# A change to a kernel

A Trainium2 kernel in Tile for eight cores. Each change is traced through the code before it is run; then its result is given, and at the end why.

## The inputs

From the reference program:

~~~python
D_MODEL = 1024
BATCH = 1
SEQ = 512
DEPTH = 2
MEM_LEN = 256
RET_HEADS = 4
RET_DK = 64
RET_DV = 128
RET_CHUNK = 256
MOBA_HEADS = 4
MOBA_DH = 64
MOBA_BLOCK = 256
MOBA_TOPK = 3
MOBA_QCHUNK = 32
MEM_HEADS = 4
MEM_DH = 64
N_GROUPS = 4
EXPERTS_PER_GROUP = 4
N_EXPERTS = N_GROUPS * EXPERTS_PER_GROUP
TOPK_IN_GROUP = 2
EXPERT_FF = 512
EPS = 1e-6
PAD_MULT = 256
RET_QK = RET_HEADS * RET_DK
RET_V = RET_HEADS * RET_DV
MOBA_W = MOBA_HEADS * MOBA_DH
MEM_W = MEM_HEADS * MEM_DH
D_MIX = RET_V + MOBA_W + MEM_W
IN_SPLITS = [RET_QK, RET_QK, RET_V, RET_V, MOBA_W, MOBA_W, MOBA_W, MEM_W]
D_IN = sum(IN_SPLITS)
SPLIT_POINTS = [int(v) for v in np.cumsum(IN_SPLITS)[:-1]]
kernel_name = "hymba_retention_moba_memory_hmoe"
_drawn_inputs = setup_float32
def setup_float32(seed: int = 0) -> dict:
    key = jax.random.key(0)
    ks = jax.random.split(key, 24)
    f32 = jnp.float32
    def nrm(k, shape, fan_in):
        return jax.random.normal(k, shape, f32) * (fan_in ** -0.5)
    def gain(k, shape):
        return 1.0 + 0.02 * jax.random.normal(k, shape, f32)
    return {
        "x": jax.random.normal(ks[0], (BATCH, SEQ, D_MODEL), f32),
        "mem": jax.random.normal(ks[1], (BATCH, MEM_LEN, D_MODEL), f32),
        "norm1_g": gain(ks[2], (DEPTH, D_MODEL)),
        "w_in": nrm(ks[3], (DEPTH, D_MODEL, D_IN), D_MODEL),
        "ret_norm_g": gain(ks[4], (DEPTH, RET_HEADS, RET_DV)),
        "moba_qn_g": gain(ks[5], (DEPTH, MOBA_DH)),
        "moba_kn_g": gain(ks[6], (DEPTH, MOBA_DH)),
        "mem_norm_g": gain(ks[7], (DEPTH, D_MODEL)),
        "w_mem_kv": nrm(ks[8], (DEPTH, D_MODEL, 2 * MEM_W), D_MODEL),
        "mem_qn_g": gain(ks[9], (DEPTH, MEM_DH)),
        "mem_kn_g": gain(ks[10], (DEPTH, MEM_DH)),
        "w_out": nrm(ks[11], (DEPTH, D_MIX, D_MODEL), D_MIX),
        "norm2_g": gain(ks[12], (DEPTH, D_MODEL)),
        "w_router_grp": nrm(ks[13], (DEPTH, D_MODEL, N_GROUPS), D_MODEL),
        "b_router_grp": 0.01 * jax.random.normal(ks[14], (DEPTH, N_GROUPS), f32),
        "w_router_exp": nrm(ks[15], (DEPTH, D_MODEL, N_EXPERTS), D_MODEL),
        "b_router_exp": 0.01 * jax.random.normal(ks[16], (DEPTH, N_EXPERTS), f32),
        "w_exp_gate": nrm(ks[17], (DEPTH, N_EXPERTS, D_MODEL, EXPERT_FF), D_MODEL),
        "w_exp_up": nrm(ks[18], (DEPTH, N_EXPERTS, D_MODEL, EXPERT_FF), D_MODEL),
        "w_exp_down": nrm(ks[19], (DEPTH, N_EXPERTS, EXPERT_FF, D_MODEL), EXPERT_FF),
    }
def setup_float32(seed=0):
    import zlib
    import numpy as np
    out = dict(_drawn_inputs(seed))
    spreads = {}
    factors = {'moba_qn_g': 4.79,
     'moba_kn_g': 4.806,
     'mem_norm_g': 5.296,
     'mem_qn_g': 7.809,
     'mem_kn_g': 8.0,
     'b_router_exp': 3.018,
     'ret_norm_g': 2.91}
    for name, (base, spread) in spreads.items():
        noise = np.random.default_rng([zlib.crc32(name.encode()), seed]).standard_normal(out[name].shape)
        drawn = base * np.exp(spread * noise) if base else spread * noise
        out[name] = __import__('jax').numpy.asarray(drawn.astype(out[name].dtype))
    for name, factor in factors.items():
        out[name] = (out[name] * factor).astype(out[name].dtype)
    return out
def setup_inputs():
    return {k: jnp.asarray(v).astype(jnp.bfloat16) for k, v in setup_float32(0).items()}
~~~

## The kernel

This version passes the check below. Parts that the changes do not touch are left out, as marked.

~~~python
import numpy as np
import ml_dtypes
import concourse.bass as bass
from concourse import mybir
BF = mybir.dt.bfloat16
F16 = mybir.dt.float16
F32 = mybir.dt.float32
I32 = mybir.dt.int32
A = mybir.AluOpType
AF = mybir.ActivationFunctionType
AX = mybir.AxisListType
G8 = [list(range(8))]
EPS = 1e-6
C = 96
ROUNDS = -(-512 // C)
def input_shard_spec():
    ex = (None, ("core_a", "core_b", "hbm"), None, None)
    return {
        "w_out": (None, None, "hbm"),
        "w_router_grp": (None, "hbm", None),
        "w_router_exp": (None, "hbm", None),
        "w_exp_gate": ex,
        "w_exp_up": ex,
        "w_exp_down": ex,
    }
def _tables():
    half = 32
    inv = 1.0 / (10000.0 ** np.linspace(0.0, 1.0, half, dtype=np.float64))
    ang = np.arange(512)[:, None] * inv[None, :]
    cos, sin = np.cos(ang).T, np.sin(ang).T
# ... lines 31 to 53 left out
def kernel(tc, ins, outs):
    nc = tc.nc
    V, S, T, P, SY = nc.vector, nc.scalar, nc.tensor, nc.gpsimd, nc.sync
# ... lines 57 to 62 left out
    es = contextlib.ExitStack()
    es2 = contextlib.ExitStack()
    cp = es.enter_context(tc.sbuf_pool(name="cp", bufs=1))
    wp = es.enter_context(tc.sbuf_pool(name="wp", bufs=1))
    ap_ = es.enter_context(tc.sbuf_pool(name="ap", bufs=1))
    pp = es.enter_context(tc.psum_pool(name="pp", bufs=6))
    pd = es.enter_context(tc.psum_pool(name="pd", bufs=2))
    over = [False]
    def ps(dt=F32):
        if over[0]:
            return pd.tile([128, 512 if dt == F32 else 1024], dt, tag="pd", name="pdt")
        return pp.tile([128, 512 if dt == F32 else 1024], dt, tag="ps", name="pst")
    TAGS = {"hT0": "bigA", "hT1": "bigA", "xa0": "bigA", "xa1": "bigA", "fa": "bigA", "yx0": "bigA", "yx1": "bigA",
            "x_sb": "bigB", "ys0": "bigB", "ys1": "bigB",
            "x_own0": "xres", "x_own1": "xres", "xm0": "xres", "xm1": "xres",
            "y0": "y", "y1": "y", "yr0": "yr", "yr1": "yr", "xg0": "xg", "xg1": "xg", "xh": "xg", "xhT": "xgT", "fo": "xg",
            "xgT0": "xgT", "xgT1": "xgT", "ksq": "m3", "kn": "m10",
            "sqj": "sqj", "sqj2": "m13", "PT": "m8", "hth0": "m12", "hth1": "m13", "tg": "m7",
            "Pm": "m2"}
    BUFS = {"bigA": 2, "xres": 2}
    def sb(shape, dt, name, pool=None, **k):
        if pool is None and name in TAGS:
            k["tag"] = TAGS[name]
            if k["tag"] in BUFS and BUFS[k["tag"]] > 1:
                k["bufs"] = BUFS[k["tag"]]
        return (pool or ap_).tile(shape, dt, name=name, **k)
    def dep(later, earlier, sync=True):
        tc.add_manual_dep(later.ins, earlier.ins.name,
                          mybir.DependencyInfo(mybir.DependencyClass.Sync if sync else mybir.DependencyClass.NoSync,
                                               mybir.DependencyReason.DATA), reason="order")
    cid = sb([128, 128], BF, "cid", cp)
    S.dma_start(out=cid[:], in_=dr["cb"][:, 0, :])
    vrow = sb([8, 128], BF, "vrow", cp)
    S.dma_start(out=vrow[:], in_=ins["norm1_g"][0].rearrange("(k p) -> k p", p=128))
    x_sb = sb([128, 4, 1024], BF, "x_sb")
    xv = ins["x"][0].rearrange("(i p) d -> p i d", p=128)
    for i in range(4):
        SY.dma_start(out=x_sb[:, i, :], in_=xv[:, i, :])
    vrow3 = sb([16, 128], BF, "vrow3", cp)
    S.dma_start(out=vrow3[:], in_=ins["mem_norm_g"][:, :].rearrange("l (k p) -> (l k) p", p=128))
    vrow2 = sb([32, 128], BF, "vrow2", cp)
    V.memset(vrow2[:], 0.0)
    P.dma_start(out=vrow2[16:18, :], in_=ins["ret_norm_g"][:, bass.ds(hd, 1), :].rearrange("l o p -> (l o) p"))
    P.dma_start(out=vrow2[18:20, 0:64], in_=ins["moba_qn_g"][:, :])
    P.dma_start(out=vrow2[20:22, 0:64], in_=ins["moba_kn_g"][:, :])
    P.dma_start(out=vrow2[22:26, :], in_=ins["norm1_g"][1, bass.ds((pid % 2) * 512, 512)].rearrange("(k p) -> k p", p=128))
    vrow4 = sb([24, 128], BF, "vrow4", cp)
    gkb = sb([128, 2, 2, 64], BF, "gkb", cp)
    P.dma_start(out=gkb[:, :, 0, :], in_=ins["mem_qn_g"][:, :].unsqueeze(0).to_broadcast([128, 2, 64]))
    P.dma_start(out=gkb[:, :, 1, :], in_=ins["mem_kn_g"][:, :].unsqueeze(0).to_broadcast([128, 2, 64]))
    P.dma_start(out=vrow4[0:16, :], in_=ins["norm2_g"][:, :].rearrange("l (k p) -> (l k) p", p=128))
    for l in range(2):
        P.dma_start(out=vrow4[16 + 4 * l:20 + 4 * l, :], in_=ins["norm2_g"][l, bass.ds((pid % 2) * 512, 512)].rearrange("(k p) -> k p", p=128))
    wi = [sb([128, 8, 384], BF, "wi0", wp, tag="wi"), None]
    q4 = pid // 4
    hq = hd * q4
    COLS = ((0, 64, hd * 64 + q4 * 1536), (64, 64, hd * 64 + q4 * 1536 + 256),
            (128, 64, hd * 128 + q4 * 1792 - hq * 64 + 512), (192, 64, hd * 128 + q4 * 1472 - hq * 64 + 576),
            (256, 128, hd * 128 + 1024))
    def load_win(l, part=range(5), gate=None):
        wv = ins["w_in"][l].rearrange("(k p) n -> p k n", p=128)
        for a in part:
            c0, n, off = COLS[a]
            off = nc.s_assert_within(SY.snap(off), 0, 2560 - n, skip_runtime_bounds_check_because="pid < 8 bounds every column offset")
            d = SY.dma_start(out=wi[l][:, :, c0:c0 + n], in_=wv[:, :, bass.ds(off, n)])
            if gate is not None:
                dep(d, gate)
    load_win(0, range(4))
    wm = [sb([128, 8, 128], BF, f"wm{l}", wp) for l in range(2)]
    def load_wm(l):
        v = ins["w_mem_kv"][l].rearrange("(k p) n -> p k n", p=128)
        SY.dma_start(out=wm[l][:, :, 0:64], in_=v[:, :, bass.ds(hd * 64, 64)])
        SY.dma_start(out=wm[l][:, :, 64:128], in_=v[:, :, bass.ds(hd * 64 + 256, 64)])
    c16 = sb([128, 2, 128], F16, "c16", cp)
    mem_sb = sb([128, 2, 1024], BF, "mem_sb", tag="yo")
    SY.dma_start(out=mem_sb[:], in_=ins["mem"][0].rearrange("(i p) d -> p i d", p=128))
    load_wm(0)
    SY.dma_start(out=c16[:], in_=dr["c16"][:])
    rot = sb([128, 2, 512], F16, "rot", cp)
    SY.dma_start(out=rot[:], in_=dr["rot"][:])
    load_win(0, (4,))
    cb = sb([128, 2, 128], BF, "cb", cp)
    SY.dma_start(out=cb[:], in_=dr["cb"][:, 1:3, :])
    tri, mS = cb[:, 0, :], cb[:, 1, :]
    identb = cid[:]
    perm16, ident16 = c16[:, 0, :], c16[:, 1, :]
    dec = sb([128, 512], F32, "dec", cp)
    SY.dma_start(out=dec[:], in_=dr["dec"][bass.ds(hd, 1)].rearrange("o p f -> (o p) f"))
    load_wm(1)
    xo_bf = sb([128, 512], BF, "xo_bf")
    SY.dma_start(out=xo_bf[:], in_=ins["x"][0, bass.ds((pid // 2) * 128, 128), bass.ds((pid % 2) * 512, 512)])
    wo = [sb([128, 8, 512], BF, "wo0", wp, tag="wo"), None]
    wr = [sb([128, 4, 20], BF, f"wr{l}", cp) for l in range(2)]
    bb = [sb([128, 20], BF, f"bb{l}", cp) for l in range(2)]
    io = sb([128, C], F16, "io", cp)
    wg = [sb([128, 2, 8, 512], BF, f"wg{l}", wp) for l in range(2)]
    wu = [sb([128, 2, 8, 512], BF, f"wu{l}", wp) for l in range(2)]
    wd = [sb([128, 2, 4, 1024], BF, "wd0", wp, tag="wd"), None]
    def load_wout(l, gate=None):
        w = ins["w_out"][l]
        for d in (SY.dma_start(out=wo[l][:, 0:4, :], in_=w[0:512, :].rearrange("(k p) n -> p k n", p=128)),
                  SY.dma_start(out=wo[l][0:64, 4:8, :], in_=w[512:768, :].rearrange("(k p) n -> p k n", p=64)),
                  SY.dma_start(out=wo[l][64:128, 4:8, :], in_=w[768:1024, :].rearrange("(k p) n -> p k n", p=64))):
            if gate is not None:
                dep(d, gate)
    def load_moe(l, part, gate=None):
        e, kind = part
        t, n = {"g": (wg, "w_exp_gate"), "u": (wu, "w_exp_up"), "d": (wd, "w_exp_down")}[kind]
        d = SY.dma_start(out=t[l][:, e], in_=ins[n][l, e].rearrange("(k p) n -> p k n", p=128))
        if gate is not None:
            dep(d, gate)
    load_wout(0)
    for l in range(2):
        SY.dma_start(out=wr[l][:, :, 0:4], in_=ins["w_router_grp"][l].rearrange("(k p) n -> p k n", p=128))
        SY.dma_start(out=wr[l][:, :, 4:20], in_=ins["w_router_exp"][l].rearrange("(k p) n -> p k n", p=128))
        SY.dma_start(out=bb[l][:, 0:4], in_=ins["b_router_grp"][l:l + 1, :].to_broadcast([128, 4]))
        SY.dma_start(out=bb[l][:, 4:20], in_=ins["b_router_exp"][l:l + 1, :].to_broadcast([128, 16]))
        if l == 0:
            SY.dma_start(out=io[:], in_=dr["io"][:])
            for part in ((0, "g"), (0, "u"), (1, "g")):
                load_moe(0, part)
    eps = sb([128, 1], F32, "eps", cp)
    V.memset(eps[:], EPS)
    ones_16 = sb([128, 128], F16, "ones_16", cp)
    V.memset(ones_16[:], 1.0)
    onesb_t = sb([128, 128], BF, "onesb", cp)
    V.memset(onesb_t[:], 1.0)
    onesb = onesb_t[:]
    wrm = sb([128, 512], F16, "wrm", cp)
    V.memset(wrm[:], 1.0)
    def warm(n, lhs=None, p=None):
        p = ps() if p is None else p
        m = None
        for _ in range(n):
            m = T.matmul(p[:], lhsT=(ones_16[:] if lhs is None else lhs), rhs=wrm[:], start=True, stop=True)
        return m
    jk = sb([128, 1], F32, "jk", cp)
    S.activation(jk[:], eps[:], AF.Exp)
    warm(7)
    pv = ps(BF)
    T.transpose(pv[:, 0:8], vrow[:, :], identb[0:8, 0:8])
    vec = sb([128, 8], F32, "vec", cp)
    V.tensor_copy(vec[:], pv[:, 0:8])
    vecm = sb([128, 16], F32, "vecm", cp)
    vec2 = sb([128, 32], F32, "vec2", cp)
    vec4 = sb([128, 24], F32, "vec4", cp)
    def rcol_from(ss, n, name):
        sd = sb([128, n], F32, name + "_sd")
        S.activation(sd[:], ss, AF.Sqrt, bias=eps[:], scale=1.0 / 1024)
        r = sb([128, n], F32, name)
        V.reciprocal(r[:], sd[:])
        return r
    def newton_steps(out, t, a, iters):
        r = [lambda: V.tensor_scalar(out=a.bitcast(I32), in0=t.bitcast(I32), scalar1=1, scalar2=None, op0=A.arith_shift_right),
             lambda: V.tensor_scalar(out=out.bitcast(I32), in0=a.bitcast(I32), scalar1=-1, scalar2=0x5F3759DF, op0=A.mult, op1=A.add)]
        for _ in range(iters):
            r += [lambda: V.tensor_tensor(out=a, in0=out, in1=out, op=A.mult),
                  lambda: V.scalar_tensor_tensor(out=a, in0=a, scalar=-0.5, in1=t, op0=A.mult, op1=A.mult),
                  lambda: V.scalar_tensor_tensor(out=out, in0=a, scalar=1.5, in1=out, op0=A.add, op1=A.mult)]
        return r
    def newton(out, t, a, iters):
        for f in newton_steps(out, t, a, iters):
            f()
    def weave(*lists):
        lists = [list(x) for x in lists]
        while any(lists):
            for x in lists:
                if x:
                    x.pop(0)()
    hT0 = sb([128, 4, 2, 4, 128], F16, "hT0")
    ss0 = sb([128, 4], F32, "ss0")
    sqj = sb([128, 1024], BF, "sqj")
    sqj2 = sb([128, 1024], BF, "sqj2")
    S.activation(sqj[:], x_sb[:, 0, :], AF.Square, accum_out=ss0[:, 0:1])
    for c in range(2):
        for k2 in range(4):
            pt = ps(BF)
            for a in range(2):
                for i in range(2):
                    k = 2 * k2 + a
                    T.transpose(pt[:, (2 * a + i) * 128:(2 * a + i + 1) * 128], x_sb[:, 2 * c + i, k * 128:(k + 1) * 128], identb)
            for a in range(2):
                k = 2 * k2 + a
                dst = hT0[:, 2 * c:2 * c + 2, k // 4, k % 4, :]
                src = pt[:, a * 256:(a + 1) * 256].rearrange("p (i t) -> p i t", i=2)
                if k2 % 2 == 0:
                    evl = V.tensor_scalar(out=dst, in0=src, scalar1=vec[:, k:k + 1], scalar2=None, op0=A.mult)
                else:
                    eva = S.activation(dst, src, AF.Copy, scale=vec[:, k:k + 1])
        if c == 0:
            warm(3)
    sq3 = V.tensor_tensor_reduce(out=sqj2[:], in0=x_sb[:, 3, :], in1=x_sb[:, 3, :], scale=1.0, scalar=0.0,
                                 op0=A.mult, op1=A.add, accum_out=ss0[:, 3:4])
    dep(sq3, evl, False)
    for i in (1, 2):
        sqa = S.activation(sqj[:], x_sb[:, i, :], AF.Square, accum_out=ss0[:, i:i + 1])
        dep(sqa, eva, False)
    rc0 = sb([128, 4], F32, "rc0")
    rt0 = sb([128, 4], F32, "rc0_t")
    ra0 = sb([128, 4], F32, "rc0_a")
    rcs = [lambda: V.tensor_scalar(out=rt0[:], in0=ss0[:], scalar1=1.0 / 1024, scalar2=EPS, op0=A.mult, op1=A.add)]
    rcs += newton_steps(rc0[:], rt0[:], ra0[:], 2)
    ev0 = sb([128, 4], F32, "ev0")
    V.tensor_scalar(out=ev0[:], in0=ss0[:], scalar1=EPS / 1024, scalar2=EPS * EPS, op0=A.mult, op1=A.add)
    pv2 = ps(BF)
    T.transpose(pv2[:, 32:48], vrow3[:, :], identb[0:16, 0:16])
    T.transpose(pv2[:, 0:32], vrow2[:, :], identb[0:32, 0:32])
    gk_ = V.tensor_copy(vecm[:], pv2[:, 32:48])
    dep(gk_, evl, False)
    gk_ = V.tensor_copy(vec2[:], pv2[:, 0:32])
    dep(gk_, evl, False)
    V.tensor_scalar(out=vec2[:, 16:18], in0=vec2[:, 16:18], scalar1=0.5, scalar2=None, op0=A.mult)
    vk = sb([128, 2], F32, "vk", cp)
    gk_ = V.scalar_tensor_tensor(out=vk[:], in0=vec2[:, 18:20], scalar=0.125, in1=vec2[:, 20:22], op0=A.mult, op1=A.mult)
# ... lines 277 to 294 left out
        def rest():
            (P if l else V).tensor_tensor(out=whi[:, :, 64:128], in0=wm[l][:, :, 64:128], in1=gb, op=A.mult)
# ... lines 297 to 312 left out
    def mem_sq():
        ssm = sb([128, 2], F32, "ssm")
        for i in range(2):
            S.activation(sqj[:], mem_sb[:, i, :], AF.Square, accum_out=ssm[:, i:i + 1])
        nt = sb([128, 2], F32, "nwt2")
        na = sb([128, 2], F32, "nwa2")
        return [lambda: V.tensor_scalar(out=nt[:], in0=ssm[:], scalar1=1.0 / 1024, scalar2=EPS, op0=A.mult, op1=A.add),
                lambda: V.tensor_scalar(out=evm[:], in0=nt[:], scalar1=EPS, scalar2=None, op0=A.mult)
                ] + newton_steps(rcm[:], nt[:], na[:], 2)
    def mem_kv_mm(l):
        pk = ps()
        for i in range(2):
            for k in range(8):
                mt = memT[:, k, i * 128:(i + 1) * 128]
                T.matmul(pk[:, i * 128:(i + 1) * 128], lhsT=mt, rhs=whl[l][:, k, 0:128], start=(k == 0), stop=False)
                T.matmul(pk[:, i * 128:i * 128 + 64], lhsT=mt, rhs=whl[l][:, k, 128:192], start=False, stop=(k == 7))
        return pk[:, 0:256].rearrange("p (i c) -> p i c", i=2)
# ... lines 330 to 341 left out
        def vals_():
            for i in range(2):
                S.activation(vm[:, i, 0:64], pkv[:, i, 64:128], AF.Copy, scale=rcm[:, i:i + 1])
        ch = [lambda: V.scalar_tensor_tensor(out=nt[:], in0=sk[:], scalar=1.0 / 64, in1=evm[:], op0=A.mult, op1=A.add)]
        ch += newton_steps(rk[:], nt[:], na[:], 2)
        def mul(dst, i):
            return lambda: V.scalar_tensor_tensor(out=dst[:, i], in0=pkv[:, i, 0:64], scalar=rk[:, i:i + 1], in1=gkm[:, l, :],
                                                  op0=A.mult, op1=A.mult)
# ... lines 350 to 352 left out
    def mem_kT(hl2):
        pt = ps(F16)
        for i in range(2):
            T.transpose(pt[:, i * 128:(i + 1) * 128], hl2[:, i].rearrange("p a b -> p (a b)"), ident16)
        kt = sb([128, 256], F16, "kT2", tag="kT2")
        V.tensor_copy(kt[:], pt[:, 0:256])
        return kt
    x_own = xo_bf
    def hk(hT, k):
        return hT[:, :, k // 4, k % 4, :]
    def hl(hT, k, i):
        return hT[:, i, k // 4, k % 4, :]
    KA, KB = (0, 1, 4, 5), (2, 3, 6, 7)
    def dup(y, lo, hi):
        return y[lo:hi, :, 0, :], y[lo:hi, :, 1, :]
    def f4(a):
        return a.rearrange("p (j t) -> p j t", j=4)
    def bc3(r, n):
        return r.unsqueeze(2).to_broadcast([r.shape[0], r.shape[1], n])
    def finish(yt, y, gain):
        for h in range(2):
# ... lines 374 to 378 left out
            if h == 0:
                if gain is None:
                    V.tensor_copy(d, src)
                else:
                    V.tensor_scalar(out=d, in0=src, scalar1=gain, scalar2=None, op0=A.mult)
            else:
                S.activation(d, src, AF.Copy, scale=1.0 if gain is None else gain)
    def mix_ret(l, hT, rc, y):
        w = wi[l]
# ... lines 388 to 397 left out
        def vg(c0, ks=range(8), p=None):
            if p is None:
                p = pd.tile([128, 512], F32, tag="pd", name="pdt")
            for i in range(4):
                for k in ks:
                    T.matmul(p[:, i * 128:(i + 1) * 128], lhsT=hl(hT, k, i), rhs=w[:, k, c0:c0 + 128], start=(k == 0 and i == 0),
                             stop=(k == 7 and i == 3))
            return p
        def qk(ks):
            for k in ks:
                T.matmul(pqk[:], lhsT=w[:, k, 0:128], rhs=hk(hT, k), start=(k == 0), stop=(k == 7))
        if l:
# ... lines 410 to 465 left out
    def mix_soft(l, hT, rc, ev, y):
# ... lines 467 to 490 left out
        def proj(c, ks=range(8)):
            if len(pj) == c:
                p = pd.tile([128, 512], F32, tag="pd", name="pdt")
                pj.append(p[:].rearrange("p (i s) -> p i s", i=2))
            for i in range(2):
                for k in ks:
                    T.matmul(pj[c][:, i, :], lhsT=hl(hT, k, 2 * c + i), rhs=w[:, k, 0:256], start=(k == 0 and i == 0), stop=(k == 7 and i == 1))
        def raw(c):
            cs = slice(2 * c, 2 * c + 2)
            p = pj[c]
            q_ = S.activation(sqs[:, cs, :], p[:, :, 0:192], AF.Square)
            S.copy(nr[:, cs, 0, :], p[:, :, 0:64])
            S.copy(nr[:, cs, 1:3, :], p[:, :, 128:192].unsqueeze(2).to_broadcast([128, 2, 2, 64]))
            return q_
        def norms(c):
            cs = slice(2 * c, 2 * c + 2)
            p = pj[c]
            return [lambda: V.tensor_reduce(out=nt[:, cs, :], in_=sqs[:, cs, :].rearrange("p i (h d) -> p i h d", h=3), axis=AX.X, op=A.add),
                    lambda: V.scalar_tensor_tensor(out=nt[:, cs, :], in0=nt[:, cs, :], scalar=1.0 / 64, in1=bc3(ev[:, cs], 3),
                                                   op0=A.mult, op1=A.add)
                    ] + newton_steps(fac[:, cs, :], nt[:, cs, :], na[:, cs, :], 2) + [
                lambda: V.tensor_tensor(out=nr[:, cs, 3, :], in0=p[:, :, 64:128], in1=bc3(fac[:, cs, 1], 64), op=A.mult)]
        def vals(c):
            for i in range(2):
                g = 2 * c + i
                S.activation(va[:, g, 0:64], pj[c][:, i, 192:256], AF.Copy, scale=rc[:, g:g + 1])
        def qTr(c):
            p1 = ps(F16)
            for i in range(2):
                T.transpose(p1[0:64, i * 128:(i + 1) * 128], nr[:, 2 * c + i, 0, :], ident16)
            S.copy(qT[:, 256 * c:256 * c + 256], p1[0:64, 0:256])
        def cqT(c):
            p1 = ps(F16)
            for i in range(2):
                T.transpose(p1[:, i * 128:(i + 1) * 128], nr[:, 2 * c + i, 1:3, :].rearrange("p a b -> p (a b)"), ident16)
            S.copy(cq[:, 256 * c:256 * c + 256], p1[:, 0:256])
        def kTr(c):
            p1 = pd.tile([128, 1024], F16, tag="pd", name="pdt") if l else ps(F16)
            for i in range(2):
                T.transpose(p1[0:64, i * 128:(i + 1) * 128], nr[:, 2 * c + i, 3, :], ident16)
            S.activation(kT[:, 256 * c:256 * c + 256], p1[0:64, 0:256], AF.Copy, scale=vk[0:64, l:l + 1])
        def mem_mm(h, n=0):
            p = ps()
            warm(n, p=p)
            for a in range(2):
                i = 2 * h + a
                T.matmul(p[:, a * 256:(a + 1) * 256], lhsT=cq[:, i * 128:(i + 1) * 128], rhs=kT2[:], start=True, stop=True)
            rs = slice(2 * h, 2 * h + 2)
            def exps():
                for a in range(2):
                    i = 2 * h + a
                    S.activation(pM[:, 2 * i:2 * i + 2, :].rearrange("p a b -> p (a b)"), p[:, a * 256:(a + 1) * 256], AF.Exp,
                                 bias=nb[:, i, 1:2], scale=fac[:, i, 2:3])
# ... lines 544 to 553 left out
            def exps():
                S.activation(pS[:, b0:b0 + i + 1, :].rearrange("p a b -> p (a b)"), p[:, 0:n], AF.Exp, bias=nb[:, i, 0:1],
                             scale=fac[:, i, 0:1])
# ... lines 557 to 559 left out
        def mobaT(lo, hi):
            p = ps(F16)
            for b in range(lo, hi):
                T.transpose(p[:, (b - lo) * 128:(b - lo + 1) * 128], pS[:, b, :], ident16)
            V.tensor_copy(tS[:, lo:hi, :].rearrange("p a b -> p (a b)"), p[:, 0:(hi - lo) * 128])
        def memTr(h):
            p = ps(F16)
            for b in range(4):
                T.transpose(p[:, b * 128:(b + 1) * 128], pM[:, 4 * h + b, :], ident16)
            d = tM[:, 4 * h:4 * h + 4, :].rearrange("p a b -> p (a b)")
            if h == 0 or l:
                V.tensor_copy(d, p[:, 0:512])
            else:
                S.copy(d, p[:, 0:512])
        def mobaPV():
            po = ps()
            for i in range(4):
                for kb in range(i + 1):
                    T.matmul(po[:, i * 66:(i + 1) * 66], lhsT=tS[:, i * (i + 1) // 2 + kb, :], rhs=va[:, kb, :], start=(kb == 0), stop=(kb == i))
            pov = po[:, 0:264].rearrange("p (i s) -> p i s", i=4)
            V.reciprocal(den[:, :, 0], pov[:, :, 64])
            V.tensor_tensor(out=yt[:, :, 0:64], in0=pov[:, :, 0:64], in1=bc3(den[:, :, 0], 64), op=A.mult)
        def memPV():
            pom = ps()
            for i in range(4):
                for kb in range(2):
                    T.matmul(pom[:, i * 66:(i + 1) * 66], lhsT=tM[:, 2 * i + kb, :], rhs=vm[:, kb, :], start=(kb == 0), stop=(kb == 1))
            pov = pom[:, 0:264].rearrange("p (i s) -> p i s", i=4)
            V.reciprocal(den[:, :, 1], pov[:, :, 64])
            V.tensor_tensor(out=yt[:, :, 64:128], in0=pov[:, :, 0:64], in1=bc3(den[:, :, 1], 64), op=A.mult)
# ... lines 590 to 629 left out
            x3()
            memTr(0)
            memTr(1)
            mobaT(0, 6)
            memPV()
            mobaT(6, 10)
            mobaPV()
            finish(yt, y, None)
        else:
            wv = mem_w(0)
            ev_ = mem_T()
            n0 = norms(0)
            weave(ev_[0:1], n0[0:1], ev_[1:], [wv])
            mn = mem_sq()
            proj(1)
            qTr(0)
            cqT(0)
            weave(n0[1:6])
            weave(n0[6:], mn, rcs)
            raw(1)
            n1 = norms(1)
            weave(n1[0:1])
            pkv = mem_kv_mm(0)
            hl2, vm, ch, vm_ = mem_kv_fin(0, pkv)
            kTr(0)
            vm_()
            qTr(1)
            cqT(1)
            mem_w(1)()
            ra, xa_ = moba_mm(0)
            rb, xb_ = moba_mm(1)
            warm(6)
            weave(n1[1:5], ch[0:4])
            weave(n1[5:], ch[4:9], ra + rb)
            xa_()
            xb_()
            kTr(1)
            weave(ch[9:])
            vals(0)
            vals(1)
            r2_, x2 = moba_mm(2)
            kT2 = mem_kT(hl2)
            r3, x3 = moba_mm(3)
            r0, x0 = mem_mm(0)
            r1, x1 = mem_mm(1)
            weave(r2_)
            x2()
            weave(r3)
            x3()
            weave(r0)
            x0()
            weave(r1)
            x1()
            mobaT(0, 6)
            mobaT(6, 10)
            memTr(0)
            memTr(1)
            mobaPV()
            memPV()
            finish(yt, y, None)
    rc, ev, hT = rc0, ev0, hT0
    for l in range(2):
        y = sb([128, 4, 2, 128], F16, f"y{l}")
        with tc.If(pid < 4) as cmp:
            mix_ret(l, hT, rc, y)
        with cmp.Else():
            with tc.manual_schedule(engines={mybir.EngineType.PE, mybir.EngineType.Activation, mybir.EngineType.DVE, mybir.EngineType.Pool}):
                mix_soft(l, hT, rc, ev, y)
        yr = sb([128, 8, 128], F16, f"yr{l}")
        with tc.collective(replica_groups=G8, shared_outs=[yr[:]], sems=1) as cc:
            inc = cc.remote_dma_broadcast_einops(yr[:], y[:].rearrange("p j b t -> p (j b) t"), remote_sem=cc.sems[0],
                                                 rearrange="R p S t -> S p R t")
            if l == 0:
                pv4 = ps(BF)
                T.transpose(pv4[:, 0:24], vrow4[:, :], identb[0:24, 0:24])
                V.tensor_copy(vec4[:], pv4[:, 0:24])
                pkv = mem_kv_mm(1)
                kvs = sb([128, 2, 128], F32, "kvs", cp)
                S.copy(kvs[:], pkv)
                mst["hl2"], mst["vm"], ch_, vm_ = mem_kv_fin(1, kvs[:])
                vm_()
            else:
                warm(3)
            cc.wait_inc(cc.sems[0], inc, acquire=[yr[:]])
        yo32 = sb([128, 1024], F32, f"yo{l}", tag="yo")
        P.memset(yo32[:], 0.0)
        yo = yo32[:].bitcast(F16).rearrange("p (k f) -> p k f", k=8)
        yoA = memT[:].bitcast(F16)
        P.memset(memT[:].rearrange("p k f -> p (k f)").bitcast(F32), 0.0)
        xm = sb([128, 512], F32, f"xm{l}")
        xg = sb([128, 512], F16, f"xg{l}")
        xgT = sb([128, 4, 128], F16, f"xgT{l}")
        sq2 = sb([128, 2], F32, f"sq2{l}")
        for h in range(2):
            cs = slice(h * 256, h * 256 + 256)
            po = ps()
            for k in range(8):
                m = T.matmul(po[:, 0:256], lhsT=yr[:, k, :], rhs=wo[l][:, k, cs], start=(k == 0), stop=(k == 7))
                if k == 0 and h == 0:
                    e2 = m
            V.tensor_tensor(out=xg[:, cs], in0=po[:, 0:256], in1=x_own[:, cs], op=A.add)
            V.tensor_tensor(out=xm[:, cs], in0=po[:, 0:256], in1=x_own[:, cs], op=A.add)
            S.activation(sqj[:, 0:256], xm[:, cs], AF.Square, accum_out=sq2[:, h:h + 1])
        if l:
            wd[1] = sb([128, 2, 4, 1024], BF, "wd1", wp, tag="wd")
            load_moe(1, (0, "d"), e2)
        st = sb([128, 24], F32, f"st{l}")
        V.memset(st[:, 21:24], 0.0)
        for h in range(2):
            ptx = ps(F16)
            for kk in range(2):
                T.transpose(ptx[:, kk * 128:(kk + 1) * 128], xg[:, (2 * h + kk) * 128:(2 * h + kk + 1) * 128], ident16)
            g = 16 + 4 * l + 2 * h
            S.activation(xgT[:, 2 * h, :], ptx[:, 0:128], AF.Copy, scale=vec4[:, g:g + 1])
            V.tensor_scalar(out=xgT[:, 2 * h + 1, :], in0=ptx[:, 128:256], scalar1=vec4[:, g + 1:g + 2], scalar2=None, op0=A.mult)
        V.tensor_tensor(out=st[:, 20:21], in0=sq2[:, 0:1], in1=sq2[:, 1:2], op=A.add)
        pl = ps()
        for kk in range(4):
            T.matmul(pl[:, 0:20], lhsT=xgT[:, kk, :], rhs=wr[l][:, kk, :], start=(kk == 0), stop=(kk == 3))
        V.tensor_copy(st[:, 0:20], pl[:, 0:20])
        xa = sb([128, 8, 512], F16, f"xa{l}")
        sa = sb([128, 8, 24], F32, f"sa{l}")
        with tc.collective(replica_groups=G8, shared_outs=[xa[:], sa[:]], sems=2) as cc:
            inc2 = cc.remote_dma_broadcast_einops(sa[:], st[:], remote_sem=cc.sems[1], repeat="R p f -> S p R f")
            inc = cc.remote_dma_broadcast_einops(xa[:], xg[:], remote_sem=cc.sems[0], repeat="R p f -> S p R f")
            cc.wait_inc(cc.sems[1], inc2, acquire=[sa[:]])
            cc.wait_inc(cc.sems[0], inc, acquire=[xa[:]])
        ms = es2.enter_context(tc.manual_schedule(engines={mybir.EngineType.PE, mybir.EngineType.Activation, mybir.EngineType.DVE}))
        wm_ = warm(14, xgT[:, 0, :])
        sm = sb([128, 4, 24], F32, f"sm{l}")
        sav = sa[:].rearrange("p (j b) f -> p j b f", b=2)
        e3 = V.tensor_tensor(out=sm[:], in0=sav[:, :, 0, :], in1=sav[:, :, 1, :], op=A.add)
        r2 = rcol_from(sm[:, :, 20], 4, f"r2_{l}")
        lg = sb([128, 4, 20], F32, f"lg{l}")
        V.tensor_tensor(out=lg[:], in0=sm[:, :, 0:20], in1=r2[:].unsqueeze(2).to_broadcast([128, 4, 20]), op=A.mult)
        V.tensor_tensor(out=lg[:], in0=lg[:], in1=bb[l][:].unsqueeze(1).to_broadcast([128, 4, 20]), op=A.add)
        if l == 0:
            for part in ((1, "u"), (0, "d"), (1, "d")):
                load_moe(0, part, e3)
            wi[1] = sb([128, 8, 384], BF, "wi1", wp, tag="wi")
            load_win(1, gate=e3)
        else:
            load_moe(1, (1, "d"), e3)
        gmax = sb([128, 4], F32, f"gmax{l}")
        em = sb([128, 4, 4], F32, f"em{l}")
        emv, myv = lg[:, :, bass.ds((pid // 2) * 4 + 4, 4)], lg[:, :, bass.ds(pid * 2 + 4, 2)]
        my = sb([128, 4, 2], F32, f"my{l}")
        V.tensor_reduce(out=gmax[:], in_=lg[:, :, 0:4], axis=AX.X, op=A.max)
        cmp_ = sb([128, 4, 2, 4], F32, f"cmp{l}")
        V.tensor_tensor(out=cmp_[:], in0=emv.unsqueeze(2).to_broadcast([128, 4, 2, 4]),
                        in1=myv.unsqueeze(3).to_broadcast([128, 4, 2, 4]), op=A.is_gt)
        sg_ = sb([128, 4], F32, f"selg{l}")
        V.tensor_tensor(out=sg_[:].unsqueeze(2), in0=lg[:, :, bass.ds(pid // 2, 1)], in1=gmax[:].unsqueeze(2), op=A.is_ge)
        above = sb([128, 4, 2], F32, f"above{l}")
        V.tensor_reduce(out=above[:], in_=cmp_[:], axis=AX.X, op=A.add)
        selb = sb([128, 8], BF, f"selb{l}")
        sel = selb[:].rearrange("p (a b) -> p a b", b=2)
        V.scalar_tensor_tensor(out=sel, in0=above[:], scalar=1.5, in1=sg_[:].unsqueeze(2).to_broadcast([128, 4, 2]),
                               op0=A.is_lt, op1=A.mult)
        pp_ = ps()
        T.matmul(pp_[:, 0:8], lhsT=tri, rhs=selb[:], start=True, stop=False)
        for i in range(3):
            n = 3 - i
            T.matmul(pp_[:, 2 * (i + 1):8].rearrange("p (a b) -> p a b", b=2), lhsT=onesb,
                     rhs=selb[:, 2 * i:2 * i + 2].unsqueeze(1).to_broadcast([128, n, 2]), start=False, stop=(i == 2))
        pc = ps()
        for i in range(4):
            T.matmul(pc[0:1, 0:2], lhsT=onesb[:, 0:1], rhs=selb[:, 2 * i:2 * i + 2], start=(i == 0), stop=(i == 3))
        warm(5)
        posm = sb([128, 4, 2], F32, f"posm{l}")
        V.scalar_tensor_tensor(out=posm[:].rearrange("p a b -> p (a b)"), in0=pp_[:, 0:8], scalar=1.0,
                               in1=selb[:], op0=A.add, op1=A.mult)
        def build(r):
            Pm = sb([128, 4, 2, C], F16, f"Pm{l}", tag="m2")
            iot = io
            if r:
                iot = sb([128, C], F16, "iot", tag="iot")
                V.tensor_scalar(out=iot[:], in0=io[:], scalar1=float(r * C), scalar2=None, op0=A.add)
            for i in range(4):
                for e in range(2):
                    b_ = (P if i == 3 and r == 0 else V).tensor_scalar(out=Pm[:, i, e, :], in0=iot[:], scalar1=posm[:, i, e:e + 1],
                                                                       scalar2=r2[:, i:i + 1], op0=A.is_equal, op1=A.mult)
                    if i == 3:
                        last = b_
                    else:
                        lastv = b_
            return Pm, last, lastv
        Pm0, pml, pmv = build(0)
        cnt = sb([1, 1], F32, f"cnt{l}")
        V.tensor_reduce(out=cnt[:], in_=pc[0:1, 0:2], axis=AX.X, op=A.max)
        cnti = sb([1, 1], I32, f"cnti{l}")
        V.tensor_copy(cnti[:], cnt[:])
        m1 = sb([128, 4], F32, f"eta{l}")
        V.tensor_copy(em[:], emv)
        V.tensor_copy(my[:], myv)
        late = V.tensor_reduce(out=m1[:], in_=em[:], axis=AX.X, op=A.max)
        eq = sb([128, 4, 4], F32, f"eq{l}")
        V.tensor_tensor(out=eq[:], in0=em[:], in1=m1[:].unsqueeze(2).to_broadcast([128, 4, 4]), op=A.is_equal)
        V.scalar_tensor_tensor(out=eq[:], in0=eq[:], scalar=-1e30, in1=em[:], op0=A.mult, op1=A.add)
        m2 = sb([128, 4], F32, f"etb{l}")
        V.tensor_reduce(out=m2[:], in_=eq[:], axis=AX.X, op=A.max)
        ex = sb([128, 4, 7], F32, f"ex{l}")
        late = V.tensor_tensor(out=ex[:, :, 0:4], in0=lg[:, :, 0:4], in1=gmax[:].unsqueeze(2).to_broadcast([128, 4, 4]), op=A.subtract)
        V.tensor_tensor(out=ex[:, :, 4:5], in0=m2[:].unsqueeze(2), in1=m1[:].unsqueeze(2), op=A.subtract)
        V.tensor_tensor(out=ex[:, :, 5:7], in0=my[:], in1=m1[:].unsqueeze(2).to_broadcast([128, 4, 2]), op=A.subtract)
        S.activation(ex[:], ex[:], AF.Exp)
        ysb = sb([128, 2, 8, 256], F16, f"ys{l}")
        ys = [ysb[:, h] for h in range(2)]
        def gather(Pm):
            tg = sb([128, 8, 2, C], F16, "tg", tag="tg")
            for k2 in range(4):
                p = ps()
                for a in range(2):
                    k = 2 * k2 + a
                    for i in range(4):
                        T.matmul(p[:, a * 2 * C:(a + 1) * 2 * C], lhsT=xa[:, 2 * i + k // 4, (k % 4) * 128:(k % 4 + 1) * 128],
                                 rhs=Pm[:, i].rearrange("p e c -> p (e c)"), start=(i == 0), stop=(i == 3))
                if k2 != 1:
                    V.tensor_tensor(out=tg[:, 2 * k2:2 * k2 + 2].rearrange("p a e c -> p a (e c)"), in0=p[:, 0:4 * C].rearrange("p (a s) -> p a s", a=2),
                                    in1=vec4[:, 8 * l + 2 * k2:8 * l + 2 * k2 + 2].unsqueeze(2).to_broadcast([128, 2, 2 * C]), op=A.mult)
                else:
                    for a in range(2):
                        k = 2 * k2 + a
                        S.activation(tg[:, k].rearrange("p e c -> p (e c)"), p[:, a * 2 * C:(a + 1) * 2 * C], AF.Copy,
                                     scale=vec4[:, 8 * l + k:8 * l + k + 1])
            return tg
        def slots(Pm, sfx):
            pw = ps()
            for e in range(2):
                for i in range(4):
                    T.matmul(pw[0:C, e:e + 1], lhsT=Pm[:, i, e, :], rhs=wtb[:, i, e:e + 1], start=(i == 0), stop=(i == 3))
            ws = sb([C, 2], F32, "ws", tag="ws" + sfx)
            V.tensor_scalar(out=ws[:], in0=pw[0:C, 0:2], scalar1=0.5, scalar2=None, op0=A.mult)
            return ws
        def slotT(Pm, sfx):
            ptp = ps(F16)
            for e in range(2):
                for i in range(4):
                    T.transpose(ptp[0:C, (e * 4 + i) * 128:(e * 4 + i + 1) * 128], Pm[:, i, e, :], ident16)
            PT = sb([C, 2, 4, 128], F16, "PTs", tag="m9" if sfx else "PT")
            S.copy(PT[:, 0].rearrange("p b c -> p (b c)"), ptp[0:C, 0:512])
            V.tensor_copy(PT[:, 1].rearrange("p b c -> p (b c)"), ptp[0:C, 512:1024])
            return PT
        def gate_up(tg, e, sfx):
            pg_, pu = ps(), ps()
            for f in range(4):
                for k in range(8):
                    T.matmul(pg_[:, f * C:(f + 1) * C], lhsT=wg[l][:, e, k, f * 128:(f + 1) * 128], rhs=tg[:, k, e, :], start=(k == 0), stop=(k == 7))
# ... lines 878 to 886 left out
        def down_mm(hid, e, h):
            p = ps()
            for f in range(4):
                T.matmul(p[0:C, :], lhsT=hid[:, f, :], rhs=wd[l][:, e, f, :].rearrange("p (b g c) -> p g b c", b=2, g=2)[:, h],
                         start=(f == 0), stop=(f == 3))
            return p
        def down_ev(p, e, ws, sfx=""):
            ye = sb([C, 512], F16, f"yeh{e}", tag=("m6", "m11")[e]) if sfx else sb([C, 512], F16, f"yeh{e}", tag=f"yeh{e}", bufs=2)
            if e == 0:
                S.activation(ye[:], p[0:C, :], AF.Copy, scale=ws[:, e:e + 1])
            else:
                V.tensor_scalar(out=ye[:], in0=p[0:C, :], scalar1=ws[:, e:e + 1], scalar2=None, op0=A.mult)
            return ye
        def half_rows(t, i):
            return t[:, 2 * i:2 * i + 2, :].rearrange("p b f -> p (b f)")
        def pre_mm(extra):
            r = {}
            for i in (2,):
                r[i] = ps()
                T.matmul(r[i][:], lhsT=ident16, rhs=half_rows(extra, i), start=True, stop=False)
            return r
        def scatter(yv, PT, dst, extra=None, pre=None):
            for i in range(4):
                pre_i = pre is not None and i in pre
                p = pre[i] if pre_i else ps()
                d = half_rows(dst, i)
                for e in range(2):
                    T.matmul(p[:], lhsT=PT[:, e, i, :], rhs=yv[e][:], start=(e == 0 and not pre_i), stop=(e == 1))
                if pre_i:
                    S.copy(d, p[:])
                else:
                    V.tensor_tensor(out=d, in0=p[:], in1=d if extra is None else half_rows(extra, i), op=A.add)
        tg0 = gather(Pm0)
        gs = sb([128, 4], F32, f"gsum{l}")
# ... lines 921 to 929 left out
        wtb = sb([128, 4, 2], BF, f"wtb{l}")
        V.tensor_tensor(out=wtb[:], in0=wt[:], in1=sel, op=A.mult)
        if l == 0:
            weave(ch_)
        nreg = nc.values_load(cnti[0:1, 0:1], min_val=0, max_val=512)
        h0 = gate_up(tg0, 0, "")
        ws0 = slots(Pm0, "")
        PT0 = slotT(Pm0, "")
        h1 = gate_up(tg0, 1, "")
        yxb = sb([128, 2, 8, 256], F16, f"yx{l}")
        yx = [yxb[:, h] for h in range(2)]
        p0 = [down_mm(h0, 0, h) for h in range(2)]
        p1 = [down_mm(h1, 1, h) for h in range(2)]
        y0_ = [down_ev(p0[h], 0, ws0) for h in range(2)]
        with tc.If(nreg > C, label=f"ov{l}"):
            over[0] = True
            for r in range(1, ROUNDS):
                Pr, _, _ = build(r)
                tr = gather(Pr)
                hr = [gate_up(tr, e, "r") for e in range(2)]
                wr_, PTr = slots(Pr, "r"), slotT(Pr, "r")
                for h, dst in ((0, yoA), (1, yo)):
                    scatter([down_ev(down_mm(hr[e], e, h), e, wr_, "r") for e in range(2)], PTr, dst)
        over[0] = False
        pre0 = pre_mm(yoA)
        y1_ = [down_ev(p1[h], 1, ws0) for h in range(2)]
        scatter([y0_[0], y1_[0]], PT0, ys[0], yoA, pre0)
        ye1 = [y0_[1], y1_[1]]
        if l == 0:
            xmh = sb([128, 512], F16, "xmh", tag="m3")
            xml = sb([128, 512], F16, "xml", tag="m1")
            late = P.tensor_copy(xmh[:], xm[:])
            dep(late, pml, False)
            P.tensor_tensor(out=xml[:], in0=xm[:], in1=xmh[:], op=A.subtract)
            x_own = sb([128, 512], F32, "x_own1")
            s1 = sb([128, 2], F32, "s1")
            xhT = sb([128, 512], F16, "xhT")
            hT = sb([128, 4, 2, 4, 128], F16, "hT1")
            sa1 = sb([128, 8, 2], F32, "sx1")
            shared = [hT[:], sa1[:]]
            hTv = hT[:].rearrange("p i b k t -> p (i b) (k t)")
        else:
            fo = sb([128, 512], BF, "fo")
            fab = sb([128, 2, 8, 256], BF, "fa")
            shared = [fab[:]]
        def reduce_T(h):
            for fb in range(2):
                p = ps()
                fs = slice(fb * 128, fb * 128 + 128)
                xs = slice(h * 256 + fb * 128, h * 256 + fb * 128 + 128)
                T.matmul(p[:, fs], lhsT=xmh[:, xs], rhs=ident16, start=True, stop=False)
                T.matmul(p[:, fs], lhsT=xml[:, xs], rhs=ident16, start=False, stop=False)
                for k in range(8):
                    T.matmul(p[:, fs], lhsT=yx[h][:, k, fs], rhs=ident16, start=False, stop=(k == 7))
                g = vec2[:, 22 + 2 * h + fb:23 + 2 * h + fb]
                if fb == 0:
                    V.tensor_scalar(out=xhT[:, xs], in0=p[:, fs], scalar1=g, scalar2=None, op0=A.mult)
                else:
                    S.activation(xhT[:, xs], p[:, fs], AF.Copy, scale=g)
        def reduce_half(h, w_):
            p = ps()
            for k in range(8):
                m = T.matmul(p[:, 0:256], lhsT=ident16, rhs=yx[h][:, k, :], start=(k == 0), stop=(k == 7))
                if k == 0 and w_ is not None:
                    dep(m, w_, False)
            cs = slice(h * 256, h * 256 + 256)
            if l == 0:
                V.tensor_tensor(out=x_own[:, cs], in0=p[:, 0:256], in1=xm[:, cs], op=A.add)
                S.activation(sqj[:, 0:256], x_own[:, cs], AF.Square, accum_out=s1[:, h:h + 1])
            else:
                V.tensor_tensor(out=fo[:, cs], in0=p[:, 0:256], in1=xm[:, cs], op=A.add)
        with tc.collective(replica_groups=G8, shared_outs=[yx[0], yx[1]] + shared, sems=5 - l) as cc:
            inc = cc.remote_dma_broadcast_einops(yx[0], ys[0], remote_sem=cc.sems[0], rearrange="R p S f -> S p R f")
            scatter(ye1, PT0, ys[1], yo, pre_mm(yo))
            inc2 = cc.remote_dma_broadcast_einops(yx[1], ys[1], remote_sem=cc.sems[1], rearrange="R p S f -> S p R f")
            es2.close()
            cc.wait_inc(cc.sems[0], inc, acquire=[yx[0]])
            wm_ = None
            incs = []
            for h in range(2):
                if h:
                    wm_ = warm(1, ys[1][:, 7, 0:128])
                    cc.wait_inc(cc.sems[1], inc2, acquire=[yx[1]])
                hs = slice(h * 256, h * 256 + 256)
                if l == 0:
                    reduce_T(h)
                    incs.append(cc.remote_dma_broadcast_einops(hTv[:, :, hs], xhT[:, hs], remote_sem=cc.sems[2 + h], repeat="R p f -> S p R f"))
                    reduce_half(h, wm_)
                else:
                    reduce_half(h, wm_)
                    incs.append(cc.remote_dma_broadcast_einops(fab[:, h], fo[:, hs], remote_sem=cc.sems[2 + h], repeat="R p f -> S p R f"))
            if l == 0:
                inc3 = cc.remote_dma_broadcast_einops(sa1[:], s1[:], remote_sem=cc.sems[4], repeat="R p f -> S p R f")
            for h in range(2):
                hs = slice(h * 256, h * 256 + 256)
                cc.wait_inc(cc.sems[2 + h], incs[h], acquire=[hTv[:, :, hs] if l == 0 else fab[:, h]])
            if l == 0:
                cc.wait_inc(cc.sems[4], inc3, acquire=[sa1[:]])
        if l == 0:
            ss1 = sb([128, 4], F32, "ss1")
            e1 = V.tensor_reduce(out=ss1[:], in_=sa1[:].rearrange("p (j b) o -> p j (b o)", b=2), axis=AX.X, op=A.add)
            for part in ((0, "g"), (0, "u"), (1, "g")):
                load_moe(1, part, e1)
            wo[1] = sb([128, 8, 512], BF, "wo1", wp, tag="wo")
            load_wout(1, e1)
            load_moe(1, (1, "u"), e1)
            rc = sb([128, 4], F32, "rc1")
            rct = sb([128, 4], F32, "rct")
            rca = sb([128, 4], F32, "rca")
            V.tensor_scalar(out=rct[:], in0=ss1[:], scalar1=1.0 / 1024, scalar2=EPS, op0=A.mult, op1=A.add)
            newton(rc[:], rct[:], rca[:], 2)
            ev = sb([128, 4], F32, "ev1")
            V.tensor_scalar(out=ev[:], in0=ss1[:], scalar1=EPS / 1024, scalar2=EPS * EPS, op0=A.mult, op1=A.add)
        else:
            ov = out[0].rearrange("(j p) (b g f) -> p j b g f", p=128, b=2, g=2)
            for h in range(2):
                fv = fab[:, h].rearrange("p (j b) f -> p j b f", b=2)
                for b in range(2):
                    (SY if b == 0 else S).dma_start(out=ov[:, :, b, h], in_=fv[:, :, b])
    es.close()
~~~

## The check

Each version is built for the chip and then run in the instruction-level simulator with its race detector on. The run must end, and the outputs must be finite and agree with the reference within bounds. A version can fail by a data race, a semaphore race, a deadlock, NaN or inf, wrong values, a read of memory that it has not written, or a refusal by the build. The simulator fills memory that was never written with NaN and refuses most reads of bytes that still belong to an earlier tile. Tile gives a tile its slot at its first write; tiles of one tag take their slots in the order in which the code first writes them, while other ready work may be reordered; a deadlock over slots is found when the kernel is built.

## Change 1, to the kernel above

~~~diff
--- before.py
+++ after.py
@@ -165,10 +165,11 @@
                   SY.dma_start(out=wo[l][64:128, 4:8, :], in_=w[768:1024, :].rearrange("(k p) n -> p k n", p=64))):
             if gate is not None:
                 dep(d, gate)
-    def load_moe(l, part, gate=None):
+    def load_moe(l, part, gate=None, half=None):
         e, kind = part
         t, n = {"g": (wg, "w_exp_gate"), "u": (wu, "w_exp_up"), "d": (wd, "w_exp_down")}[kind]
-        d = SY.dma_start(out=t[l][:, e], in_=ins[n][l, e].rearrange("(k p) n -> p k n", p=128))
+        ks = slice(0, t[l].shape[2]) if half is None else slice(4 * half, 4 * half + 4)
+        d = SY.dma_start(out=t[l][:, e, ks], in_=ins[n][l, e].rearrange("(k p) n -> p k n", p=128)[:, ks])
         if gate is not None:
             dep(d, gate)
     load_wout(0)
@@ -732,7 +733,7 @@
             S.activation(sqj[:, 0:256], xm[:, cs], AF.Square, accum_out=sq2[:, h:h + 1])
         if l:
             wd[1] = sb([128, 2, 4, 1024], BF, "wd1", wp, tag="wd")
-            load_moe(1, (0, "d"), e2)
+            load_moe(1, (1, "u"), e2, 0)
         st = sb([128, 24], F32, f"st{l}")
         V.memset(st[:, 21:24], 0.0)
         for h in range(2):
@@ -769,6 +770,8 @@
             wi[1] = sb([128, 8, 384], BF, "wi1", wp, tag="wi")
             load_win(1, gate=e3)
         else:
+            load_moe(1, (1, "u"), e3, 1)
+            load_moe(1, (0, "d"), e3)
             load_moe(1, (1, "d"), e3)
         gmax = sb([128, 4], F32, f"gmax{l}")
         em = sb([128, 4, 4], F32, f"em{l}")
@@ -1032,7 +1035,6 @@
                 load_moe(1, part, e1)
             wo[1] = sb([128, 8, 512], BF, "wo1", wp, tag="wo")
             load_wout(1, e1)
-            load_moe(1, (1, "u"), e1)
             rc = sb([128, 4], F32, "rc1")
             rct = sb([128, 4], F32, "rct")
             rca = sb([128, 4], F32, "rca")
~~~

### Trace

1. Hunks in order.
 - `load_moe` gains `half`, a slice `ks`, and indexes both sides of the DMA with it. All callers are touched.
 - Layer 1, after the `po` loop: the e2-gated load of `(0, "d")` becomes the e2-gated first half of `(1, "u")`.
 - Layer 1, after `e3`: adds the second half of `(1, "u")` and all of `(0, "d")`, ahead of the kept `(1, "d")`.
 - End of layer 0: the e1-gated `(1, "u")` load is removed.
 - Tiles touched: `wu1`, and `wd1` of tag `wd`. No PSUM bank, hand-made semaphore or collective changes.

2. Do old callers still move the same bytes? With `half=None`, `ks = slice(0, t[l].shape[2])`. `wg` and `wu` are `[128, 2, 8, 512]`, so `ks` is 0:8. The source of 1024 rows viewed as `(k p) n` with p=128 also has k = 8. `wd` is `[128, 2, 4, 1024]`, so `ks` is 0:4, and 512 source rows give k = 4. Every full call covers the same region as before. `t[l]` is indexed one line earlier than the DMA; is it ever None there? `wd[1]` is set to a tile before any `load_moe(1, (., "d"))`, and the calls at the end of layer 0 use only `wg` and `wu`, which hold both layers.

3. Are the half calls bound correctly? `load_moe(1, (1, "u"), e2, 0)` passes gate=e2 and half=0. The test is `half is None`, so 0 does not fall into the full branch: `slice(0, 4)`. The second call gives `slice(4, 8)`. Destinations are `wu[1][:, 1, 0:4]` and `wu[1][:, 1, 4:8]`, each [128, 4, 512]. The sources are k 0..3 and k 4..7, also [128, 4, 512]. The union is all 8 k-blocks and the two are disjoint, so the two DMAs in flight name no common byte. Partition dim stays 128 in dim 0, and the last dim is a contiguous 1024-byte run, about 4 runs per partition and far from 65,535 descriptors per engine. Both sides are bf16, so no cast on the SP queue.

4. Does every read of layer-1 expert 1 up weights follow its writes? The reader is `gate_up(tg0, 1, "")`, and `gate_up(tr, e, "r")` in the overflow block. Part of `gate_up` is left out, but both calls stand after `gather(Pm0)`, later in the code than both loads. The removed e1 load was the only former writer of `wu[1][:, 1]`; the two halves replace it under the same tile. Tile tracks read-after-write against each DMA, so PE waits for both completions. No reader of `wu[1]` lies between the old place and the new ones: the mixing and routing of layer 1 use `wi`, `wo`, `wr`.

5. Does `wu1` keep its slot? Its tag is its own name, and its first write is still `(0, "u")` gated by e1. Nothing new is allocated, so no space sum is needed.

6. Tag `wd`, one slot: `wd0` was last read by `down_mm` of layer 0, before `y1_` and in the overflow block. `wd1` was first written after e2; it is now first written after e3. Could the later first write close a cycle? The slot waits on layer-0 matmuls, all issued before layer 1. The e3 gate waits on the `sa` collective, whose send needs `st` from `pl`, with no use of `wd1`. Readers of `wd1` are `down_mm` calls after this point. The first write now falls inside `manual_schedule` for PE, Activation and DVE; SP is not among them, and the DMA asks nothing of a later instruction on those engines. No cycle forms.

7. Is `(0, "d")` fully loaded before use? The e3 call writes `wd[1][:, 0]` over k 0..3, and `(1, "d")` writes `wd[1][:, 1]`. `down_mm(h0, 0, h)` and `down_mm(h1, 1, h)` read exactly these, f = 0..3. Disjoint e indices keep the two DMAs apart.

8. Could the gates stall the SP queue against something a gate needs? e2 is the k=0, h=0 matmul of layer 1, needing `yr` and `wo[1]`; `load_wout(1, e1)` precedes it and is gated by e1, besides the slot of `wo0`, last read by layer-0 matmuls. e3 is a DVE add that needs `sa`, a small broadcast ahead of it in the code. The neighbours behind e3 on SP are weight loads and finally the output DMAs, none an input to e3. `dep` uses the Sync class, and both gates already exist when called.

9. The collective around `sa` and `xa` can overlap the first-half load. The load writes only local `wu1`; the shared outputs are `xa` and `sa`. No bytes meet, and neither is a transpose DMA.

10. Weighing: no fault was found. The riskiest new access is the split `wu[1][:, 1]`, closed by `slice(4 * half, 4 * half + 4)` at 0 and 1 before `h1 = gate_up(tg0, 1, "")`; the late first write of `wd1` is next, closed by layer-0 readers that never wait on layer 1. The forecast is a pass.

Verdict before the run: it passes the check (chance of passing: 92 in 100).

### Result

The version passed the check.

## Why change 1 passed

A near version read memory that it had not written, or went out of bounds:

~~~text
concourse.bass_interp.WorkerFailure: Worker process crashed during simulation: 1 (exit code 1), 2 (exit code 1), 3 (exit code 1), 4 (exit code 1), 5 (exit code 1), 6 (exit code 1), 7 (exit code 1), 8 (exit code 1)
Worker 1 raised RuntimeError: Attempt to read data for sbuf tensor wg0_170 (id: 28) accessed memory that's uninitialized
(The other workers' errors are in this exception's `raised`, and on stderr.)
~~~

From that version to this one:

~~~diff
--- before.py
+++ after.py
@@ -169,5 +169,5 @@
         e, kind = part
         t, n = {"g": (wg, "w_exp_gate"), "u": (wu, "w_exp_up"), "d": (wd, "w_exp_down")}[kind]
-        ks = slice(0, 4) if half is None else slice(2 * half, 2 * half + 2)
+        ks = slice(0, t[l].shape[2]) if half is None else slice(4 * half, 4 * half + 4)
         d = SY.dma_start(out=t[l][:, e, ks], in_=ins[n][l, e].rearrange("(k p) n -> p k n", p=128)[:, ks])
         if gate is not None:
~~~

The version holds because each load still fills what `gate_up` and `down_mm` read. The easiest place to break was the block range. `wg` and `wu` are `[128, 2, 8, 512]`, while `wd` is `[128, 2, 4, 1024]`, so one helper serves tiles with 8 and with 4 k-blocks. `ks = slice(0, t[l].shape[2]) if half is None else slice(4 * half, 4 * half + 4)` gives 0:8 for full gate and up loads, 0:4 for full down loads, and 0:4 plus 4:8 for the two halves of `wu[1][:, 1]`.

The near version had `slice(0, 4)` for full loads and `slice(2 * half, 2 * half + 2)` for halves. Full loads of `wg0` then left blocks 4 to 7 unwritten, and `gate_up` reads `wg[l][:, e, k, ...]` for k in `range(8)`. The message names exactly this tensor: "sbuf tensor wg0_170 ... uninitialized"; the likely reader is the first layer's gate matmul at k = 4. Its halves would also have left blocks 4 to 7 of `wu[1][:, 1]` empty, which that run did not reach. The deciding rule, that in the simulator a plain matmul may not read unwritten SBUF, comes from the message and its likely reader; the sizes come from the code.

On a chip. No chip run of this version is shown, and a pass in the simulator leaves that open.

The trace in hindsight. The forecast was right. Steps 2 and 3 decided it: full loads cover 8 or 4 blocks by `t[l].shape[2]`, and the halves cover 0:4 and 4:8. The count in step 3, "about 4 runs per partition and far from 65,535 descriptors per engine", stands: 4 blocks of 512 bf16 give 4 source runs of 1024 bytes in each of 128 partitions, and 8 partitions per engine give 32 such runs. Step 4 rested partly on the left-out body of `gate_up`, whose printed gate loop uses `range(8)`; the up loop is not printed. The pass settles the slot question of step 6 and the gate question of step 8 for the build and simulator.

To carry over. When a load helper shared by tiles of different block counts gains a partial range, compute the range for each tile kind and for each half, and compare the union with the reader's loop.
